# Low halves of the layer-A weights made by a negated ScalarE copy and an accumulating GpSimd DMA instead of a VectorE subtraction

A Trainium2 kernel in raw Bass, reviewed for correctness before it was run.

## The reference

~~~python
import jax, jax.numpy as jnp
from jax import lax
import numpy as np
D_MODEL = 1024
BATCH = 1
SEQ = 512
DEPTH = 2
EXPAND = 2
E_WIDTH = EXPAND * D_MODEL
CONV_W = 3
CHUNK = 128
SG_HEADS = 8
SG_HEAD_DIM = E_WIDTH // SG_HEADS
N_MIXERS = 2
N_A = (DEPTH + 1) // 2
N_B = DEPTH // 2
EPS = 1e-6
kernel_name = "hybrid_shortconv_gmlp_adaln_encoder"
def _rmsnorm(x, g):
    xf = x.astype(jnp.float32)
    y = xf * lax.rsqrt(jnp.mean(xf * xf, axis=-1, keepdims=True) + EPS)
    return (y * g.astype(jnp.float32)).astype(x.dtype)
def _layernorm(x, g, b):
    xf = x.astype(jnp.float32)
    mu = jnp.mean(xf, axis=-1, keepdims=True)
    var = jnp.mean(jnp.square(xf - mu), axis=-1, keepdims=True)
    y = (xf - mu) * lax.rsqrt(var + EPS)
    return (y * g.astype(jnp.float32) + b.astype(jnp.float32)).astype(x.dtype)
def _modulation(c, w_mod, b_mod):
    m = jax.nn.silu(c) @ w_mod + b_mod
    shift, scale, gate = jnp.split(m, 3, axis=-1)
    return shift[:, None, :], scale[:, None, :], gate[:, None, :]
def _short_conv_mixer(h, w_in, w_conv, w_out):
    proj = h @ w_in
    z, bg, cg, xh = jnp.split(proj, 4, axis=-1)
    y = cg * xh
    yp = jnp.pad(y, ((0, 0), (1, 1), (0, 0)))
    y = (yp[:, :-2] * w_conv[:, 0] + yp[:, 1:-1] * w_conv[:, 1]
         + yp[:, 2:] * w_conv[:, 2])
    y = bg * y * jax.nn.silu(z)
    return y @ w_out
def _spatial_gating_mixer(h, w_in, ln_g, ln_b, w_s, b_s, w_out):
    bsz, s, _ = h.shape
    proj = h @ w_in
    z = proj[..., :E_WIDTH]
    uv = jax.nn.gelu(proj[..., E_WIDTH:], approximate=False)
    u, v = jnp.split(uv, 2, axis=-1)
    v = _layernorm(v, ln_g, ln_b)
    vc = v.reshape(bsz, s // CHUNK, CHUNK, SG_HEADS, SG_HEAD_DIM)
    sv = jnp.einsum('gpq,bnqge->bnpge', w_s, vc) + b_s.T[None, None, :, :, None]
    sv = sv.reshape(bsz, s, E_WIDTH)
    y = u * sv * jax.nn.silu(z)
    return y @ w_out
def setup_inputs(seed: int = 0) -> dict:
    key = jax.random.key(seed)
    ks = jax.random.split(key, 16)
    f32 = jnp.float32
    D, E = D_MODEL, E_WIDTH
    x = jax.random.normal(ks[0], (BATCH, SEQ, D), f32)
    c = jax.random.normal(ks[1], (BATCH, D), f32)
    norm_g = 1.0 + 0.05 * jax.random.normal(ks[2], (DEPTH, D), f32)
    w_mod = 0.2 * D ** -0.5 * jax.random.normal(ks[3], (DEPTH, D, 3 * D), f32)
    b_mod = 0.02 * jax.random.normal(ks[4], (DEPTH, 3 * D), f32)
    a_w_in = D ** -0.5 * jax.random.normal(ks[5], (N_A, D, 4 * E), f32)
    a_w_conv = CONV_W ** -0.5 * jax.random.normal(ks[6], (N_A, E, CONV_W), f32)
    a_w_out = E ** -0.5 * jax.random.normal(ks[7], (N_A, E, D), f32)
    b_w_in = D ** -0.5 * jax.random.normal(ks[8], (N_B, D, 3 * E), f32)
    b_ln_g = 1.0 + 0.05 * jax.random.normal(ks[9], (N_B, E), f32)
    b_ln_b = 0.02 * jax.random.normal(ks[10], (N_B, E), f32)
    b_w_s = CHUNK ** -0.5 * jax.random.normal(ks[11], (N_B, SG_HEADS, CHUNK, CHUNK), f32)
    b_b_s = 1.0 + 0.1 * jax.random.normal(ks[12], (N_B, SG_HEADS, CHUNK), f32)
    b_w_out = E ** -0.5 * jax.random.normal(ks[13], (N_B, E, D), f32)
    final_g = 1.0 + 0.05 * jax.random.normal(ks[14], (D,), f32)
    return {"x": x, "c": c, "norm_g": norm_g, "w_mod": w_mod, "b_mod": b_mod,
            "a_w_in": a_w_in, "a_w_conv": a_w_conv, "a_w_out": a_w_out,
            "b_w_in": b_w_in, "b_ln_g": b_ln_g, "b_ln_b": b_ln_b,
            "b_w_s": b_w_s, "b_b_s": b_b_s, "b_w_out": b_w_out,
            "final_g": final_g}
def reference(x, c, norm_g, w_mod, b_mod, a_w_in, a_w_conv, a_w_out,
              b_w_in, b_ln_g, b_ln_b, b_w_s, b_b_s, b_w_out, final_g):
    for i in range(DEPTH):
        shift, scale, gate = _modulation(c, w_mod[i], b_mod[i])
        h = _rmsnorm(x, norm_g[i]) * (1.0 + scale) + shift
        j = i // N_MIXERS
        if i % N_MIXERS == 0:
            y = _short_conv_mixer(h, a_w_in[j], a_w_conv[j], a_w_out[j])
        else:
            y = _spatial_gating_mixer(h, b_w_in[j], b_ln_g[j], b_ln_b[j],
                                      b_w_s[j], b_b_s[j], b_w_out[j])
        x = x + gate * y
    return _rmsnorm(x, final_g)
_drawn_inputs = setup_inputs
def setup_inputs(seed=0):
    import zlib
    import numpy as np
    out = dict(_drawn_inputs(seed))
    spreads = {}
    factors = {'norm_g': 5.288, 'b_mod': 3.064, 'b_ln_g': 45.952, 'b_ln_b': 189.746, 'b_b_s': 23.921}
    for name, (base, spread) in spreads.items():
        noise = np.random.default_rng([zlib.crc32(name.encode()), seed]).standard_normal(out[name].shape)
        drawn = base * np.exp(spread * noise) if base else spread * noise
        out[name] = __import__('jax').numpy.asarray(drawn.astype(out[name].dtype))
    for name, factor in factors.items():
        out[name] = (out[name] * factor).astype(out[name].dtype)
    return out
~~~

## The kernel before

This version passed the check below.

Parts that the change does not touch are left out, as marked.

~~~python
from contextlib import ExitStack
import numpy as np
import concourse.bass as bass
from concourse import mybir
F32 = mybir.dt.float32
F32R = mybir.dt.float32r
ACT = mybir.ActivationFunctionType
ALU = mybir.AluOpType
P = 128
D = 1024
S = 512
E = 2048
KD = D // P
KE = E // P
NCH = S // P
HALF = S // 2
EPS = 1e-6
SLOT = 1024
RING = 4
N_RSQRT = 6
X_STEPS = KD + 2 + 1
SQUARES = KD + 2
SQ_STEPS = 1 + 6 + 2
SQ_START = 5
DIRECT = (3, 5)
FREE = 2
WARM = (15, 3, 12)
WARM_END = 8
LEAD = 3
PAIRS = KE // 2
DPAIRS = KD // 2
W_AOUT = 8 * PAIRS
W_BV = W_AOUT + 4 * DPAIRS
W_BUZ = W_BV + 16
W_BOUT = W_BUZ + 4 * PAIRS
W_END = W_BOUT + 4 * DPAIRS
Q_END = 4 * DPAIRS + 4 * PAIRS + W_END
Q_MINUS_W = Q_END - W_END
START_ORDER = (["s0"] * 4 + [0] + ["s1"] * 4 + [2, 1] + ["s2"] * 4 + [3] + ["s3"] * 4
               + [5, 4, "m0", 6, "m1", 7, "m2", "m3", 8, 9, 10])
S_AT = [[q for q, what in enumerate(START_ORDER) if what == f"s{kp}"] for kp in range(4)]
CUT_ORDER = [what for what in START_ORDER if not isinstance(what, str)]
Q_START = len(START_ORDER)
A_ORDER = ["m0", 0, 1, "m1", 2, 3, "m2", 4, "m3", 5, 6, 7]
A_MOD_AT = [A_ORDER.index(f"m{k}") for k in range(4)]
A_W_AT = [A_ORDER.index(k) for k in range(8)]
A_Q0 = Q_START - len(A_ORDER)
C_NORM = 0
C_BMOD = C_NORM + 2 * KD
C_C = C_BMOD + 6 * KD
C_LNG = C_C + KD
C_LNB = C_LNG + KE
C_FG = C_LNB + KE
C_CONV = C_FG + KD
N_COL = C_CONV + 3 * KE
def build(nc, stream, xt, cols_d, wst_d, bs_d, out):
    ctx = ExitStack()
    with ctx:
        def sb(name, shape, dt=F32):
            return ctx.enter_context(nc.sbuf_tensor(name, shape, dt))
        def sem(name):
            return ctx.enter_context(nc.semaphore(name))
        raw = sb("raw", [P, RING, SLOT])
        w_hi = sb("w_hi", [P, RING, SLOT], F32R)
        w_lo = sb("w_lo", [P, RING, SLOT], F32R)
        x = sb("x", [P, KD, S])
        h_hi = sb("h_hi", [P, KD, S], F32R)
# ... lines 68 to 93 left out
        pp = [ctx.enter_context(nc.psum_tensor(f"pp{b}", [P, S], F32)) for b in range(4)]
        p_aux = ctx.enter_context(nc.psum_tensor("p_aux", [P, 4, S], F32))
        p_small, p_rstd = p_aux[:, 0, :], p_aux[:, 1, :]
        p_pair = [p_aux[:, 2 + u, :] for u in range(2)]
        landed = [sem(f"landed{j}") for j in range(RING)]
        consumed = sem("consumed")
        hi_cut = sem("hi_cut")
        blocks = sem("blocks")
        cols_in, x_in, ws_in, bs_in = sem("cols_in"), [sem(f"x_in{k}") for k in range(4)], sem("ws_in"), sem("bs_in")
        consts = sem("consts")
        sc_ready = sem("sc_ready")
        acc_used = sem("acc_used")
        ws_hi_cut, ws_cut = sem("ws_hi_cut"), sem("ws_cut")
        rs_summed = sem("rs_summed")
        sq_ready = sem("sq_ready")
        sq_odd = sem("sq_odd")
        direct_done = sem("direct_done")
        sq_added = sem("sq_added")
        stat_sum, var_ready, power_ready = sem("stat_sum"), sem("var_ready"), sem("power_ready")
        half_done = sem("half_done")
        diag_ready, rstd_bc = sem("diag_ready"), sem("rstd_bc")
        rstd_copied = sem("rstd_copied")
        amp_ready = sem("amp_ready")
        h_scaled = sem("h_scaled")
        h_made, h_hi_cut, h_cut = sem("h_made"), sem("h_hi_cut"), sem("h_cut")
        cg_ready, xh_used, sz_ready, bg_used = sem("cg_ready"), sem("xh_used"), sem("sz_ready"), sem("bg_used")
        y_cut = sem("y_cut")
        x_updated = sem("x_updated")
        v_gelu, v_cut = sem("v_gelu"), sem("v_cut")
        u_gelu = sem("u_gelu")
        vn_cut, sv_done, sv_used = sem("vn_cut"), sem("sv_done"), sem("sv_used")
        z_silu = sem("z_silu")
        out_ready, out_sent = sem("out_ready"), sem("out_sent")
        dve_step = sem("dve_step")
        def q_round(q):
            return 16 * (q // RING + 1)
        ALL = slice(0, S)
        halves = [slice(0, HALF), slice(HALF, S)]
        def x_squared(k):
            return tmp[:, k, :] if k < 4 else (rs_bc, bs_bc)[k // 2 - 2][:, S * (k % 2):S * (k % 2 + 1)]
        def last_bank(layer, half):
            return 2 * ((layer + 1 + half) % 2)
        def v_bank(st):
            return pp[(st + 2) % 4]
        p_half = [p_rstd, p_pair[0]]
        free_at_start = {"act": [sz_ready, u_gelu, z_silu], "pe": [sv_done, blocks],
                         "dve": [bg_used, y_cut, x_updated, v_cut]}
        block = ctx.enter_context(nc.Block())
        @block.sync
        def _(sp):
            sp.dma_start(cols[:, :], cols_d[:, :]).then_inc(cols_in, 16)
            for k in range(4):
                sp.dma_start(x[:, 2 * k:2 * k + 2, :], xt[:, 2 * k:2 * k + 2, :]).then_inc(x_in[k], 16)
            for q in range(RING):
                sp.dma_start(raw[:, q, :], stream[q, :, :]).then_inc(landed[q], 16)
            with sp.Fori(1, Q_END // RING) as r:
                for j in range(RING):
                    sp.wait_ge(consumed, RING * r + (j - RING + 1))
                    sp.dma_start(raw[:, j, :], stream[RING * r + j, :, :]).then_inc(landed[j], 16)
            for n in range(KD):
                half, k = n // DPAIRS, 2 * (n % DPAIRS)
                sp.wait_ge(out_ready, 2 * n + 2)
                at = slice(HALF * half, HALF * (half + 1))
                sp.dma_start(out[:, k:k + 2, at], x[:, k:k + 2, at]).then_inc(out_sent, 16)
            sp.wait_ge(out_sent, 16 * KD)
        @block.gpsimd
        def _(pool):
            pool.memset(ident[:, :], 0.0).then_inc(consts, 1)
            pool.memset(ones[:, :], 1.0).then_inc(consts, 1)
            pool.wait_ge(consts, 2)
            pool.affine_select(out=ident[:, :], in_=ident[:, :], compare_op=ALU.not_equal, fill=1.0, base=0,
                               pattern=[[-1, P]], channel_multiplier=1).then_inc(consts, 1)
            pool.memset(minus_half[:, :], -0.5).then_inc(consts, 1)
            pool.wait_ge(consts, 4)
            for n, k in enumerate((3, 5)):
                pool.wait_ge(sq_ready, k + 1)
                if n:
                    pool.wait_ge(sq_odd, n)
                pool.tensor_tensor(work[:, 0, :], work[:, 0, :] if n else x_squared(1), x_squared(k),
                                   ALU.add).then_inc(sq_odd, 1)
            for k in range(N_RSQRT):
                pool.wait_ge(var_ready, k + 1)
                pool.tensor_tensor(rstd[:, :], variance[:, :], minus_half[:, :], ALU.pow).then_inc(power_ready, 1)
                if k == 0:
                    pool.wait_ge(rstd_copied, 1)
                    for kp in range(1, DPAIRS + 2):
                        if kp > 1:
                            kt = 2 * kp - 3
                            pool.wait_ge(h_hi_cut, kt + 1)
                            pool.wait_ge(h_cut, kt)
                            pool.tensor_tensor(h_lo[:, kt, :], tmp[:, kt % 4, :], h_hi[:, kt, :].bitcast(F32),
                                               ALU.subtract).then_inc(h_cut, 1)
                        for kt in (2 * kp, 2 * kp + 1):
                            if kt < KD:
                                if kt >= 4:
                                    pool.wait_ge(h_cut, kt - 3)
                                pool.tensor_tensor(tmp[:, kt % 4, :], x[:, kt, :], work[:, 1, :],
                                                   ALU.mult).then_inc(h_scaled, 1)
                if k in (0, 2):
                    pool.wait_ge(stat_sum, k + 1)
                    pool.memset(ssum[:, :], 0.0).then_inc(sq_added, 1)
        @block.scalar
        def _(act):
            for s in free_at_start["act"]:
                act.sem_inc(s, FREE)
            def cut_hi(w, slot, land, first=False):
                act.wait_ge(landed[slot[1]], land)
                if not first:
                    act.wait_ge(blocks, 2 * w - (2 * LEAD - FREE))
                act.activation(w_hi[:, slot[0], :], raw[:, slot[1], :], ACT.Copy).then_inc(hi_cut, 1)
            def cut_hi_start(w):
                q = START_ORDER.index(w)
                cut_hi(w, (w % 4, q % 4), q_round(q), first=w < LEAD)
            def cut_hi_late(n, s):
                w = s + LEAD
                cut_hi(4 * n + w, (w % 4, w % 4), 16 * (n + Q_MINUS_W // 4 + w // 4 + 1))
            def h_tiles(layer, done, tiles, at):
                for k in tiles:
                    act.wait_ge(h_scaled, done + k + 1)
                    act.activation(tmp[:, k % 4, at], tmp[:, k % 4, at], ACT.Identity,
                                   scale=amp[:, KD * layer + k:KD * layer + k + 1],
                                   bias=mod[:, 3 * KD * layer + k:3 * KD * layer + k + 1]).then_inc(h_made, 1)
                    act.wait_ge(h_made, done + k + 1)
                    act.activation(h_hi[:, k, at], tmp[:, k % 4, at], ACT.Copy).then_inc(h_hi_cut, 1)
            act.wait_ge(cols_in, 16)
            act.activation(silu_c[:, :], cols[:, C_C:C_C + KD], ACT.Silu).then_inc(sc_ready, 1)
            for k in range(KD):
                act.wait_ge(x_in[k // 2], 16)
                act.activation(x_squared(k), x[:, k, :], ACT.Square).then_inc(sq_ready, 1)
            for kp, before, after in ((0, [0], [2]), (1, [1], []), (2, [3], [5]), (3, [4], [6])):
                if kp == 0:
                    act.wait_ge(consts, 3)
                    act.wait_ge(power_ready, 1)
                    act.wait_ge(sq_added, SQ_START)
                    for st in range(2):
                        ins = act.activation(work[:, 0, P * st:P * (st + 1)], ident[:, :], ACT.Copy,
                                             scale=rstd[:, st:st + 1])
                    ins.then_inc(diag_ready, 1)
                    cut_hi_start(0)
                    act.wait_ge(h_scaled, 2)
                    act.activation(work[:, 1, :], p_rstd[:, :], ACT.Copy).then_inc(rstd_copied, 1)
                if kp:
                    for w in before:
                        cut_hi_start(w)
                act.wait_ge(amp_ready, kp + 1)
                h_tiles(0, 0, (2 * kp, 2 * kp + 1), ALL)
                for w in after:
                    cut_hi_start(w)
            act.dma_start(rs_bc[:, :], wst_d[:, :]).then_inc(ws_in, 16)
            act.dma_start(bs_bc[:, :], bs_d[:, :]).then_inc(bs_in, 16)
            for u in range(2):
                act.wait_ge(blocks, FREE + 9)
                act.wait_ge(h_cut, KD)
                act.activation(tmp[:, 2 + u, :], pp[u][:, :], ACT.Copy).then_inc(cg_ready, 1)
            cut_hi_start(7)
            cut_hi_start(8)
            for u in range(2):
                act.wait_ge(blocks, FREE + 10 + u + 1)
                act.activation(tmp[:, u, :], p_pair[u][:, :], ACT.Silu).then_inc(sz_ready, 1)
            cut_hi_start(9)
            cut_hi_start(10)
            with act.Fori(1, PAIRS) as i:
                for s in range(8):
                    q = A_Q0 + A_W_AT[s]
                    cut_hi(8 * i + (s + LEAD), ((s + LEAD) % 4, q % 4), 48 * i + q_round(q))
                    if s == 2:
                        act.wait_ge(y_cut, 2 * i + FREE)
                        for u in range(2):
                            act.wait_ge(blocks, 16 * i + (FREE + 2 + u + 1))
                            act.activation(tmp[:, 2 + u, :], pp[u][:, :], ACT.Copy).then_inc(cg_ready, 1)
                    if s == 6:
                        for u in range(2):
                            act.wait_ge(blocks, 16 * i + (FREE + 10 + u + 1))
                            act.activation(tmp[:, u, :], pp[u][:, :], ACT.Silu).then_inc(sz_ready, 1)
            def square_x(layer, j):
                for u in range(2):
                    act.wait_ge(x_updated, 2 * j + (X_STEPS * layer + FREE + u + 2))
                    act.wait_ge(sq_added, 2 * j + (SQ_START + SQ_STEPS * layer + 1))
                    act.activation(tmp[:, 2 + u, :], x[:, bass.ds(2 * j + u, 1), :], ACT.Square).then_inc(sq_ready, 1)
            def square_half(layer, half):
                for u in range(2):
                    act.wait_ge(x_updated, X_STEPS * layer + FREE + 1 + 6 + 2 * half + u + 1)
                    if half == 1:
                        act.wait_ge(stat_sum, 2 * layer + 2)
                    act.activation(work[:, 1, HALF * u:HALF * (u + 1)], x[:, 6 + u, halves[half]],
                                   ACT.Square).then_inc(sq_ready, 1)
            act.wait_ge(ws_in, 16)
            act.activation(ws[:, :, 0, :], rs_bc[:, :].rearrange("q (h p) -> q h p", p=P),
                           ACT.Copy).then_inc(ws_hi_cut, 1)
            act.wait_ge(consts, 3)
            act.activation(ones_r[:, :], ones[:, :], ACT.Copy).then_inc(ws_hi_cut, 1)
            with act.Fori(0, DPAIRS - 1) as j:
                for s in range(4):
                    cut_hi_late(j + W_AOUT // 4, s)
                square_x(0, j)
            act.wait_ge(rs_summed, 1)
            for n in range(2):
                act.activation(rs_bc[:, n * S:(n + 1) * S], p_pair[n][:, :], ACT.Copy).then_inc(sv_used, 1)
            last = W_AOUT // 4 + DPAIRS - 1
            cut_hi_late(last, 0)
# ... lines 294 to 314 left out
            v_gelus(0, (2, 3), lambda st: (blocks, FREE + 2 * W_BV + 6 + st - 1))
            with act.Fori(1, 4) as c:
                for s in range(4):
                    cut_hi_late(c + W_BV // 4, s)
                act.wait_ge(v_cut, 4 * c + FREE)
                v_gelus(c, range(NCH), lambda st: (blocks, 8 * c + (FREE + 2 * W_BV + 6 + st // 2 + 1)))
            with act.Fori(0, PAIRS) as i:
                for s in range(4):
                    cut_hi_late(i + W_BUZ // 4, s)
# ... lines 324 to 329 left out
                for u in range(2):
                    act.wait_ge(blocks, 8 * i + (FREE + 2 * W_BUZ + 6 + u + 1))
                    act.activation(tmp[:, u, :], pp[u][:, :], ACT.Silu).then_inc(z_silu, 1)
            with act.Fori(0, DPAIRS - 1) as j:
                for s in range(4):
                    cut_hi_late(j + W_BOUT // 4, s)
# ... lines 336 to 340 left out
        def _(pe):
            for s in free_at_start["pe"]:
                pe.sem_inc(s, FREE)
            def unit(out, stationary, rhs_hi, rhs_lo, kts, first, last):
                for n, kt in enumerate(kts):
# ... lines 346 to 350 left out
            def weights(ring, u, width=256):
                return lambda n: tuple(a[:, ring, width * n + P * u:width * n + P * (u + 1)] for a in (w_hi, w_lo))
            def rows(a, at=ALL):
                return lambda kt: a[:, kt, at]
# ... lines 355 to 357 left out
            def mod_columns(pairs, used, begun=False):
                pe.wait_ge(consumed, used)
                for col, parts in pairs:
                    for n, part in enumerate(parts):
# ... lines 362 to 382 left out
            def direct_columns():
                for n, kt in enumerate(DIRECT):
                    q = S_AT[0][kt // 2]
                    pe.wait_ge(landed[q % 4], q_round(q))
                    for t in range(4):
                        at = S * (kt % 2) + P * t
                        mm = pe.matmul(p_small[:, t:t + 1], raw[:, q % 4, at:at + P], silu_c[:, kt:kt + 1],
                                       start=n == 0 and t == 0, stop=False, skip_group_check=True)
                    mm.then_inc(direct_done, 1)
# ... lines 392 to 404 left out
            for kp in range(4):
                w = (0, 1, 3, 4)[kp]
                pe.wait_ge(consumed, START_ORDER.index(w) + 1)
                def part(b, u, n, stationary, moving, start, stop):
                    at = slice(S * n + P * (2 * b + u), S * n + P * (2 * b + u + 1))
                    return pe.matmul(pp[2 * b + u][:, :], stationary[:, w % 4, at], moving[:, 2 * kp + n, :],
                                     start=start, stop=stop)
                for n in range(2):
                    k = 2 * kp + n
                    if k == 0:
                        pe.wait_ge(h_hi_cut, 1)
                        for s in (w_hi, w_lo):
                            for b in range(2):
                                for u in range(2):
                                    part(b, u, n, s, h_hi, s is w_hi, False)
                    pe.wait_ge(h_cut, k + 1)
                    for b in range(2):
                        for u in range(2):
                            if k:
                                part(b, u, n, w_hi, h_hi, False, False)
                                part(b, u, n, w_lo, h_hi, False, False)
                            mm = part(b, u, n, w_hi, h_lo, False, k == KD - 1)
                        if n == 1:
# ... lines 428 to 430 left out
                w = (2, 5)[kp // 2]
                pe.wait_ge(consumed, START_ORDER.index(w) + 1)
                for u in range(2):
                    for n in range(2):
                        k = 2 * kp + n
                        at = slice(256 * (k % 4) + P * u, 256 * (k % 4) + P * (u + 1))
                        mm = unit(p_pair[u][:, :], lambda _: (w_hi[:, w % 4, at], w_lo[:, w % 4, at]),
                                  rows(h_hi), rows(h_lo), (k,), k == 0, k == KD - 1)
                    if kp % 2:
                        mm.then_inc(blocks, 1)
            pe.wait_ge(xh_used, 2)
            for w in (6, 7):
                pe.wait_ge(consumed, START_ORDER.index(w) + 1)
                for u in range(2):
                    unit(pp[2 + u][:, :], weights(w % 4, u), rows(h_hi), rows(h_lo), range(4 * (w - 6), 4 * (w - 5)),
# ... lines 446 to 448 left out
            pe.wait_ge(sz_ready, 2 + FREE)
            with pe.Fori(1, PAIRS) as i:
                for s in range(8):
                    q = A_Q0 - 12 + A_W_AT[s + 8 - LEAD] if s < LEAD else A_Q0 + A_W_AT[s - LEAD]
                    pe.wait_ge(consumed, 12 * i + (q + 1))
                    if s == 0:
                        pe.wait_ge(sz_ready, 2 * i + FREE)
# ... lines 456 to 464 left out
                    if s in (4, 6):
                        n = s // 2 - 2
                        group_columns(n, 12 * i + (A_Q0 + A_MOD_AT[2 * n + 1] + 1))
            def out_slot(layer, w0, j, s):
                pe.wait_ge(consumed, 4 * j + (w0 + s + Q_MINUS_W + 1))
                pe.wait_ge(y_cut, KE * layer + 4 * (s + 1) + FREE)
            def out_product(layer, w0, j):
# ... lines 472 to 514 left out
            for half in range(2):
# ... lines 516 to 519 left out
                for s in range(4):
                    pe.wait_ge(consumed, W_BV + s + Q_MINUS_W + 1)
                    for n in range(2):
                        pe.wait_ge(h_cut, KD * (1 + half) + 2 * s + n + 1)
# ... lines 524 to 532 left out
                if half == 0:
                    mm.then_inc(half_done, 2)
            with pe.Fori(1, 4) as c:
                for s in range(4):
                    pe.wait_ge(consumed, 4 * c + (W_BV + s + Q_MINUS_W + 1))
                    for st in range(NCH):
                        if s == 0:
# ... lines 540 to 544 left out
            pe.wait_ge(v_gelu, 14)
            with pe.Fori(0, PAIRS) as i:
                for s in range(4):
                    pe.wait_ge(consumed, 4 * i + (W_BUZ + s + Q_MINUS_W + 1))
                    if s == 0:
                        pe.wait_ge(u_gelu, 2 * i + FREE)
# ... lines 551 to 570 left out
            pe.wait_ge(u_gelu, KE + FREE)
            with pe.Fori(0, DPAIRS - 1) as j:
                out_product(1, W_BOUT, j)
            pe.wait_ge(z_silu, KE + FREE)
# ... lines 575 to 580 left out
        def _(dve):
            for s in free_at_start["dve"]:
                dve.sem_inc(s, FREE)
            dve.sem_inc(x_updated, 1)
            at = [0]
            def step(ins):
# ... lines 587 to 591 left out
            def loop(start, end, steps, body):
                base = at[0]
                with dve.Fori(start, end) as i:
                    at[0] = i * steps + (base - start * steps)
                    body(i)
                at[0] = base + (end - start) * steps
            def f32(ap):
                return ap.bitcast(F32)
            def cut_lo(n, slot):
                dve.wait_ge(hi_cut, n)
                dve.tensor_tensor(w_lo[:, slot[0], :], raw[:, slot[1], :], f32(w_hi[:, slot[0], :]),
                                  ALU.subtract).then_inc(consumed, 1)
            def cut_lo_start(w):
                cut_lo(CUT_ORDER.index(w) + 1, (w % 4, START_ORDER.index(w) % 4))
            def cut_lo_late(n, s):
                w = s + LEAD
                cut_lo(4 * n + (w + 1), (w % 4, w % 4))
            start_at = [None, 0]
            def start_tile(kp, kt):
                q, n = S_AT[kp][kt // 2], kt % 2
                a, w = acc[:, kp % 2, :], raw[:, q % 4, S * n:S * (n + 1)]
                if n == 0:
                    dve.wait_ge(landed[q % 4], q_round(q))
                if kt:
                    dve.wait_ge(*start_at)
                    ins = dve.scalar_tensor_tensor(out=a, in0=w, scalar=silu_c[:, kt:kt + 1], in1=a,
                                                   op0=ALU.mult, op1=ALU.add)
                else:
                    ins = dve.tensor_scalar(a, w, silu_c[:, kt:kt + 1], None, ALU.mult)
                if n == 0:
                    start_at[:] = dve_step, step(ins)
                else:
                    ins.then_inc(consumed, 1)
                    start_at[:] = consumed, q + 1
            def release(n):
                dve.wait_ge(direct_done, n + 1)
                dve.sem_inc(consumed, 1)
            def start_tiles(kp, *kts):
                for kt in kts:
                    start_tile(kp, kt)
            def mod_slot(rq, land, half, buf, used, wait_acc=None):
# ... lines 633 to 635 left out
                if half:
                    dve.wait_ge(consumed, used)
                for n in range(4):
                    kt = 4 * half + n
                    w = raw[:, rq, 256 * n:256 * (n + 1)]
                    a = acc[:, buf, 0:256]
                    if kt == 0:
                        ins = dve.tensor_scalar(a, w, silu_c[:, kt:kt + 1], None, ALU.mult)
                    else:
                        if n:
                            after(at[0])
                        ins = dve.scalar_tensor_tensor(out=a, in0=w, scalar=silu_c[:, kt:kt + 1], in1=a,
                                                       op0=ALU.mult, op1=ALU.add)
                    if n < 3:
                        step(ins)
                    else:
                        ins.then_inc(consumed, 1)
            def add_squares(layer, ready, n, src, where):
                dve.wait_ge(sq_ready, ready + (KD + SQUARES * layer))
                dve.wait_ge(sq_added, n + (SQ_START + SQ_STEPS * layer))
                dve.tensor_tensor(ssum[:, where], ssum[:, where], src, ALU.add).then_inc(sq_added, 1)
            def rsqrt(k, src, scale, n):
                dve.tensor_scalar(variance[:, 0:n], src, scale, EPS, ALU.mult, ALU.add).then_inc(var_ready, 1)
            def diagonals(k, n, first):
                dve.wait_ge(power_ready, k)
# ... lines 661 to 665 left out
                ins.then_inc(diag_ready, 1)
            def scale_pair(kp, scale, where):
                for k in (2 * kp, 2 * kp + 1):
                    dve.tensor_tensor(tmp[:, k % 4, where], x[:, k, where], scale, ALU.mult).then_inc(h_scaled, 1)
            def cut_h_pair(done, kp, where):
                for k in (2 * kp, 2 * kp + 1):
# ... lines 672 to 676 left out
            for n, k in enumerate((2, 4, 6, 7)):
# ... lines 678 to 680 left out
                dve.tensor_tensor(ssum[:, :], ssum[:, :] if n else x_squared(0), x_squared(k),
                                  ALU.add).then_inc(sq_added, 1)
            dve.wait_ge(sc_ready, 1)
            start_tiles(0, 0)
            dve.wait_ge(sq_odd, 2)
            dve.wait_ge(sq_added, 4)
            dve.tensor_tensor(ssum[:, :], ssum[:, :], work[:, 0, :], ALU.add).then_inc(sq_added, 1)
            start_tiles(0, 1)
            dve.wait_ge(stat_sum, 1)
# ... lines 690 to 702 left out
            for kp in range(4):
# ... lines 704 to 707 left out
                n = step(dve.scalar_tensor_tensor(out=amp[:, k:k + 2], in0=p_small[:, 4 * kp:4 * kp + 2], scalar=1.0,
                                                  in1=cols[:, C_BMOD + KD + k:C_BMOD + KD + k + 2],
                                                  op0=ALU.add, op1=ALU.add))
                m = step(dve.tensor_tensor(mod[:, k:k + 2], p_small[:, 4 * kp + 2:4 * kp + 4],
                                           cols[:, C_BMOD + k:C_BMOD + k + 2], ALU.add))
                after(m)
                dve.tensor_tensor(amp[:, k:k + 2], amp[:, k:k + 2], cols[:, C_NORM + k:C_NORM + k + 2],
# ... lines 715 to 717 left out
                if kp < 3:
                    start_tiles(kp + 1, *((0, 1) if kp in (0, 2) else (0,)))
                cut_h_tile(0, 2 * kp, ALL)
                if kp < 3:
                    start_tiles(kp + 1, *((2, 3) if kp in (0, 2) else (1, 2, 3)))
                if kp < 3:
                    start_tiles(kp + 1, 4, 5, 6, 7)
                if kp % 2 == 0:
                    cut_lo_start((2, 5)[kp // 2])
            def group_slot(i, k):
                if isinstance(i, int):
                    q = START_ORDER.index(f"m{k}")
                    mod_slot(q % 4, q_round(q), k % 2, k // 2, q, 4 if k % 2 == 0 else None)
                else:
                    q = A_Q0 + A_MOD_AT[k]
                    mod_slot(q % 4, 48 * i + q_round(q), k % 2, k // 2, 12 * i + q,
                             2 * i + (3 + k // 2) if k % 2 == 0 else None)
            def convolve(i, u, n, t):
                w = cols[:, bass.ds(2 * i + (C_CONV + KE * t + u), 1)]
                if t == 1:
                    dve.wait_ge(xh_used, 2 * i + (u + 1))
                    return step(dve.tensor_scalar(work[:, u, :], tmp[:, 2 + u, :], w, None, ALU.mult))
                after(n)
                to, fro = ((1, S), (0, S - 1)) if t == 0 else ((0, S - 1), (1, S))
                return step(dve.scalar_tensor_tensor(out=work[:, u, to[0]:to[1]], in0=tmp[:, 2 + u, fro[0]:fro[1]],
                                                     scalar=w, in1=work[:, u, to[0]:to[1]],
                                                     op0=ALU.mult, op1=ALU.add))
            def layer_a(i):
                first = isinstance(i, int)
                def cut(s):
                    if first:
                        cut_lo_start(s + LEAD)
                    else:
                        q = A_Q0 + A_W_AT[s]
                        cut_lo(8 * i + (s + LEAD + 1), ((s + LEAD) % 4, q % 4))
                if not first:
                    group_slot(i, 0)
                    cut(0)
                    cut(1)
                    group_slot(i, 1)
                    cut(2)
                    cut(3)
                    group_slot(i, 2)
                else:
                    group_slot(i, 0)
                    cut(3)
                    group_slot(i, 1)
                for u in range(2):
                    dve.wait_ge(cg_ready, 2 * i + (u + 1))
                    dve.wait_ge(blocks, 16 * i + (FREE + (10 if first else 6 + u + 1)))
                    dve.tensor_tensor(tmp[:, 2 + u, :], tmp[:, 2 + u, :], pp[2 + u][:, :],
                                      ALU.mult).then_inc(xh_used, 1)
                cut(4)
                n = [convolve(i, u, None, 1) for u in range(2)]
                n = [convolve(i, u, n[u], 0) for u in range(2)]
                n = [convolve(i, u, n[u], 2) for u in range(2)]
                if first:
                    group_slot(i, 2)
                group_slot(i, 3)
                cut(5)
                cut(6)
                for u in range(2):
                    after(n[u])
                    dve.wait_ge(sz_ready, 2 * i + (FREE + u + 1))
                    n[u] = step(dve.tensor_tensor(work[:, u, :], work[:, u, :], tmp[:, u, :], ALU.mult))
                cut(7)
                for u in range(2):
                    after(n[u])
# ... lines 786 to 789 left out
                step(dve.tensor_tensor(mod[:, bass.ds(4 * i + 16, 4)], p_small[:, 0:4],
                                       cols[:, bass.ds(4 * i + (C_BMOD + 16), 4)], ALU.add))
            def cut_y(i, made, base):
                n = []
# ... lines 794 to 801 left out
            layer_a(0)
            loop(1, PAIRS, 4 * 3 + 3 * 2 + 2 + 2 + 1, layer_a)
            def gate(layer, k):
                c = 3 * KD * layer + 2 * KD
                return mod[:, bass.ds(k + c, 1)] if not isinstance(k, int) else mod[:, c + k:c + k + 1]
            def update_x(layer, j):
                for u in range(2):
# ... lines 809 to 811 left out
                    dve.scalar_tensor_tensor(out=xa, in0=pp[2 * layer + u][:, :], scalar=gate(layer, 2 * j + u), in1=xa,
                                             op0=ALU.mult, op1=ALU.add).then_inc(x_updated, 1)
                for u in range(2):
                    add_squares(layer, 2 * j + (u + 1), 2 * j + (u + 1), tmp[:, 2 + u, :], ALL)
            def update_half(layer, half):
                w = (W_AOUT, W_BOUT)[layer]
                for u in range(2):
# ... lines 819 to 823 left out
                    dve.scalar_tensor_tensor(out=xa, in0=pp[last_bank(layer, half) + u][:, 0:HALF],
                                             scalar=gate(layer, 6 + u), in1=xa,
                                             op0=ALU.mult, op1=ALU.add).then_inc(x_updated, 1)
                    if u == 0 and layer == 1:
                        add_half(layer, half)
# ... lines 829 to 837 left out
            dve.scalar_tensor_tensor(
                out=amp[:, KD:2 * KD], in0=mod[:, 4 * KD:5 * KD], scalar=1.0,
                in1=cols[:, C_NORM + KD:C_NORM + 2 * KD], op0=ALU.add, op1=ALU.mult)
            with dve.Fori(0, DPAIRS - 1) as j:
                for s in range(4):
                    cut_lo_late(j + W_AOUT // 4, s)
# ... lines 844 to 914 left out
            def layer_b_uz(i):
# ... lines 916 to 921 left out
                for st in range(NCH):
                    src_hi, src_lo = (a[:, bass.ds(2 * i, 2), P * st:P * (st + 1)] for a in (y_hi, y_lo))
                    n.append(step(dve.scalar_tensor_tensor(out=vt[:, :, st, :], in0=f32(src_hi),
                                                           scalar=mv[:, st, 0:1], in1=f32(src_lo),
                                                           op0=ALU.subtract, op1=ALU.add)))
                for st in range(NCH):
                    after(n[st])
# ... lines 929 to 938 left out
                for u in range(2):
                    n.append(step(dve.scalar_tensor_tensor(
                        out=term[:, u, :], in0=rs_bc[:, bass.ds(P * i, P)],
                        scalar=cols[:, bass.ds(2 * i + (C_LNB + u), 1)], in1=bs_bc[:, bass.ds(P * i, P)],
                        op0=ALU.mult, op1=ALU.add)))
                cut_lo_late(i + W_BUZ // 4, 2)
                dve.wait_ge(vn_cut, 4 * i + 4)
# ... lines 946 to 948 left out
                for u in range(2):
# ... lines 950 to 952 left out
                    n[u] = step(dve.scalar_tensor_tensor(out=out[u], in0=mixed[u][:, :, 0, :], scalar=gain[u], in1=tb,
                                                         op0=ALU.mult, op1=ALU.add))
                for u in range(2):
                    after(n[u])
                    dve.scalar_tensor_tensor(out=out[u], in0=mixed[u][:, :, 1, :], scalar=gain[u], in1=out[u],
                                             op0=ALU.mult, op1=ALU.add).then_inc(sv_used, 1)
                n = []
                for u in range(2):
# ... lines 961 to 968 left out
                cut_y(i, dve_step, n[0] - 1)
            loop(0, PAIRS, 4 + 4 + 2 + 2 + 2 + 2 + 2, layer_b_uz)
            dve.sem_inc(x_updated, 1)
            with dve.Fori(0, DPAIRS - 1) as j:
# ... lines 973 to 1025 left out
def kernel(x, c, norm_g, w_mod, b_mod, a_w_in, a_w_conv, a_w_out, b_w_in, b_ln_g, b_ln_b, b_w_s, b_b_s, b_w_out,
# ... lines 1027 to 1041 left out
    args = [nc.dram_tensor(f"in_{n}", v.shape, F32, kind="ExternalInput").ap() for n, v in arrays.items()]
    out = nc.dram_tensor("out_t", (P, KD, S), F32, kind="ExternalOutput").ap()
# ... lines 1044 to 1047 left out
~~~

## The change

VectorE is loaded in the layer-A loop, and its `raw - w_hi` subtraction for each weight slot is moved elsewhere. ScalarE writes `w_lo = -raw` rounded to float32r, which is `-w_hi`. A GpSimd DMA then adds the same stream slot from DRAM onto it, leaving `raw - w_hi`. VectorE only waits for that DMA and raises `consumed`, so SP and PE keep their existing waits.

~~~diff
--- before.py
+++ after.py
@@ -124,8 +124,10 @@
         vn_cut, sv_done, sv_used = sem("vn_cut"), sem("sv_done"), sem("sv_used")
         z_silu = sem("z_silu")
         out_ready, out_sent = sem("out_ready"), sem("out_sent")
         dve_step = sem("dve_step")
+        neg_cut = sem("neg_cut")
+        lo_in = [sem(f"lo_in{j}") for j in range(RING)]
         def q_round(q):
             return 16 * (q // RING + 1)
         ALL = slice(0, S)
         halves = [slice(0, HALF), slice(HALF, S)]
@@ -191,8 +193,14 @@
                                                    ALU.mult).then_inc(h_scaled, 1)
                 if k in (0, 2):
                     pool.wait_ge(stat_sum, k + 1)
                     pool.memset(ssum[:, :], 0.0).then_inc(sq_added, 1)
+                if k == 0:
+                    with pool.Fori(1, PAIRS) as i:
+                        for s in range(8):
+                            pool.wait_ge(neg_cut, 8 * i + (s + 1 - 8))
+                            pool.dma_start(w_lo[:, (s + LEAD) % 4, :], stream[12 * i + (A_Q0 + A_W_AT[s]), :, :],
+                                           accum_op=ALU.add).then_inc(lo_in[(s + LEAD) % 4], 16)
         @block.scalar
         def _(act):
             for s in free_at_start["act"]:
                 act.sem_inc(s, FREE)
@@ -255,8 +263,9 @@
             with act.Fori(1, PAIRS) as i:
                 for s in range(8):
                     q = A_Q0 + A_W_AT[s]
                     cut_hi(8 * i + (s + LEAD), ((s + LEAD) % 4, q % 4), 48 * i + q_round(q))
+                    act.activation(w_lo[:, (s + LEAD) % 4, :], raw[:, q % 4, :], ACT.Copy, scale=-1.0).then_inc(neg_cut, 1)
                     if s == 2:
                         act.wait_ge(y_cut, 2 * i + FREE)
                         for u in range(2):
                             act.wait_ge(blocks, 16 * i + (FREE + 2 + u + 1))
@@ -747,10 +756,10 @@
                 def cut(s):
                     if first:
                         cut_lo_start(s + LEAD)
                     else:
-                        q = A_Q0 + A_W_AT[s]
-                        cut_lo(8 * i + (s + LEAD + 1), ((s + LEAD) % 4, q % 4))
+                        dve.wait_ge(lo_in[(s + LEAD) % 4], 32 * i + (16 * (s // 4 + 1) - 32))
+                        dve.sem_inc(consumed, 1)
                 if not first:
                     group_slot(i, 0)
                     cut(0)
                     cut(1)
~~~

## The check

The check is the build for the chip, then a run in the instruction-level simulator with its race detector on. The run must end, and the outputs must be finite and agree with the reference within bounds. The ways it can end:

A. it passes
B. a data race: two accesses to the same memory (SBUF, PSUM or DRAM) that nothing orders, a PSUM bank conflict among them
C. a semaphore race: a wait that different increments can meet, or an increment or clear that is not ordered with a wait and can change what the wait sees
D. deadlock or hang: instructions wait on each other for ever, whether the build finds the cycle, the simulator stops, or the run times out
E. NaN or inf turns up in an output or on the way
F. wrong values: finite, but they differ from the reference by more than the check allows
G. a read of memory that was never written or still holds another tile's data, or an access out of bounds
H. the build refuses the kernel: no space, an operand or instruction that the hardware rules do not allow, or a check of the builder such as low-precision accumulation
I. the chip stops the program with an error

## The review, before the run

**Order of `consumed` (least trusted).** Before, every `consumed` increment in this loop was attached to a VectorE engine instruction: `ins.then_inc(consumed, 1)` in `mod_slot`, and the `tensor_tensor` in `cut_lo`. Those complete in order, so count q+1 meant that slots 0 to q were finished. Now `cut(s)` is `dve.wait_ge(lo_in[...])` then `dve.sem_inc(consumed, 1)`, which computes nothing. The Trainium skill's PSUM page says that semaphore ops run on the sequencer, which waits for earlier instructions to be dispatched, not completed.

Take i = 1, where `A_Q0` = 31 - 12 = 19.
- Slot m0 is q = 31, and cuts 0 and 1 are q = 32 and 33. `consumed` stands at 31.
- `group_slot(i, 0)` issues four operations; only the last raises `consumed`. Nothing waits for that last one before `cut(0)`.
- If `lo_in[3]` already holds 16, the `sem_inc` can take `consumed` to 32 while the last operation still reads `raw[:, 3, 768:1024]`.
- SP waits for 32 before it loads q = 35 into the same ring slot 3. Either increment can meet that wait.

`lo_in` depends on ScalarE, GpSimd and the DMA, not on m0, so it gives no order. The next `dve.wait_ge(consumed, used)`, in `group_slot(i, 1)`, needs 34 and comes after both bare increments. The same shape recurs at m1 → `cut(2)`, m2 → `cut(4)` and m3 → `cut(5)`. The DMA's latency probably hides this in time, but no edge orders it. The older `release` also uses a bare increment; its call sites are not shown, so it does not prove the pattern safe.

**`w_lo` reuse.** The negated copy follows `cut_hi`, whose wait is `blocks >= 2*w - 4`. For w = 11 that is 18: two for each of w = 0 to 7, plus FREE. Slot 3's last reader, w = 7, is therefore done. Safe.

**`w_hi` visibility to PE.** VectorE no longer waits on `hi_cut` here. The later ScalarE instruction's `neg_cut` covers the earlier hi copy by in-order completion. The old code relies on the same for `diag_ready`. Safe.

**Counts.** `neg_cut` rises 8 × 7 = 56; GpSimd's last wait is 8·7 + 8 - 8 = 56. Each `lo_in` gets two DMAs of 16 per trip; the waits are 16 and 32 at i = 1, and 208 and 224 at i = 7. The next DMA on a slot follows the previous one's wait through PE, `blocks`, ScalarE and `neg_cut`. `hi_cut` is still raised, so the absolute waits in `cut_lo_late` hold.

**Indices.** `stream[12*i + (A_Q0 + A_W_AT[s])]` runs up to 84 + 19 + 11 = 114, below `Q_END` = 192. It is the q that ScalarE reads from `raw`, since 12i is a multiple of 4.

**Deadlock.** GpSimd enters its loop after the first statistics and its `ssum` memset. Its next rsqrt is for layer 1, after layer A. ScalarE does not wait on the new semaphores. No new cycle found.

**Uninitialised data and numerics.** ScalarE writes the whole slot before the accumulate reads it. `ACT.Copy` with a scale is already used for the diagonals. Symmetric rounding makes the copy exactly `-w_hi`, so adding raw gives the former low part. A DMA model that rounded the source to float32r before adding would leave zero.

**Build.** The Trainium skill's DMA page puts both accumulate and the cast into float32r on the GpSimd path, and the DMA is issued there. Whether the two may be combined in one DMA is not shown, so some risk of refusal remains.

Chances: A 0.29, B 0.11, C 0.38, D 0.03, E 0.01, F 0.06, G 0.01, H 0.10, I 0.01.

Forecast: C.

## The result

The version failed with a semaphore race.

~~~text
SemaphoreRace: DVE (I-2884) increments semaphore 104:consumed from 32 to 33 and is not ordered after SP (I-3784)'s wait for it >= 32, which can be met by DVE (I-2878) (incremented it to 32) and also by this update: on hardware the wait may pass after either.
~~~

## The repair

A later version passed the same check. Against the failing version:

~~~diff
--- before.py
+++ after.py
@@ -119,19 +119,19 @@
         cg_ready, xh_used, sz_ready, bg_used = sem("cg_ready"), sem("xh_used"), sem("sz_ready"), sem("bg_used")
         y_cut = sem("y_cut")
         x_updated = sem("x_updated")
         v_gelu, v_cut = sem("v_gelu"), sem("v_cut")
         u_gelu = sem("u_gelu")
         vn_cut, sv_done, sv_used = sem("vn_cut"), sem("sv_done"), sem("sv_used")
         z_silu = sem("z_silu")
         out_ready, out_sent = sem("out_ready"), sem("out_sent")
         dve_step = sem("dve_step")
-        neg_cut = sem("neg_cut")
+        neg_cut, lo_begun = sem("neg_cut"), sem("lo_begun")
         lo_in = [sem(f"lo_in{j}") for j in range(RING)]
         def q_round(q):
             return 16 * (q // RING + 1)
         ALL = slice(0, S)
         halves = [slice(0, HALF), slice(HALF, S)]
         def x_squared(k):
             return tmp[:, k, :] if k < 4 else (rs_bc, bs_bc)[k // 2 - 2][:, S * (k % 2):S * (k % 2 + 1)]
         def last_bank(layer, half):
             return 2 * ((layer + 1 + half) % 2)
@@ -192,19 +192,20 @@
                                 pool.tensor_tensor(tmp[:, kt % 4, :], x[:, kt, :], work[:, 1, :],
                                                    ALU.mult).then_inc(h_scaled, 1)
                 if k in (0, 2):
                     pool.wait_ge(stat_sum, k + 1)
                     pool.memset(ssum[:, :], 0.0).then_inc(sq_added, 1)
                 if k == 0:
                     with pool.Fori(1, PAIRS) as i:
                         for s in range(8):
                             pool.wait_ge(neg_cut, 8 * i + (s + 1 - 8))
-                            pool.dma_start(w_lo[:, (s + LEAD) % 4, :], stream[12 * i + (A_Q0 + A_W_AT[s]), :, :],
+                            pool.sem_inc(lo_begun, 1)
+                            pool.dma_start(w_lo[:, (s + LEAD) % 4, :].bitcast(F32), raw[:, (A_Q0 + A_W_AT[s]) % 4, :],
                                            accum_op=ALU.add).then_inc(lo_in[(s + LEAD) % 4], 16)
         @block.scalar
         def _(act):
             for s in free_at_start["act"]:
                 act.sem_inc(s, FREE)
             def cut_hi(w, slot, land, first=False):
                 act.wait_ge(landed[slot[1]], land)
                 if not first:
                     act.wait_ge(blocks, 2 * w - (2 * LEAD - FREE))
@@ -752,19 +753,19 @@
                                                      scalar=w, in1=work[:, u, to[0]:to[1]],
                                                      op0=ALU.mult, op1=ALU.add))
             def layer_a(i):
                 first = isinstance(i, int)
                 def cut(s):
                     if first:
                         cut_lo_start(s + LEAD)
                     else:
                         dve.wait_ge(lo_in[(s + LEAD) % 4], 32 * i + (16 * (s // 4 + 1) - 32))
-                        dve.sem_inc(consumed, 1)
+                        dve.engine_nop().then_inc(consumed, 1)
                 if not first:
                     group_slot(i, 0)
                     cut(0)
                     cut(1)
                     group_slot(i, 1)
                     cut(2)
                     cut(3)
                     group_slot(i, 2)
                 else:
~~~

## Which parts matter

Each of these was run through the same check:

- only the part of the repair at lines 128 to 128 (from `neg_cut = sem("neg_cut")`) of the failing version: failed with a semaphore race, as before
- only the part of the repair at lines 761 to 761 (from `dve.sem_inc(consumed, 1)`) of the failing version: passed the check

## Why

**The fault.** In loop trips, `cut(s)` became two lines:

- `dve.wait_ge(lo_in[(s + LEAD) % 4], 32 * i + (16 * (s // 4 + 1) - 32))`
- `dve.sem_inc(consumed, 1)`

Before the change, `consumed` was raised here by the `tensor_tensor` in `cut_lo`, an engine instruction queued behind the previous VectorE work. A bare `sem_inc` is executed by the sequencer, so it need not wait for an engine instruction that is already dispatched.

**The arithmetic.** `START_ORDER` has 31 entries, so `A_Q0` is 31 - 12 = 19. At i = 1 the slot m0 is q = 31, and `cut(0)` releases q = 32. The 31 start slots leave `consumed` at 31. The last operation of `group_slot(i, 0)` takes it to 32 through `ins.then_inc(consumed, 1)`, and the `sem_inc` in `cut(0)` takes it to 33. By these values they are I-2878 and I-2884.

SP waits with `sp.wait_ge(consumed, RING * r + (j - RING + 1))`. The value 32 belongs to r = 8, j = 3, the load of q = 35 into ring slot 3, where m0's data lies.

Nothing between the two increments waits for the first. `cut(0)` waits only for `lo_in[3]` to reach 16. That needs the ScalarE copies of q = 32 and the GpSimd DMA, none of which waits for m0. If the `sem_inc` lands first, it makes the 32 itself and SP passes while m0's last operation is still outstanding. That is the message: the wait for 32 can be met by I-2878 "and also by this update".

The code has the same shape at m1 before `cut(2)`, m2 before `cut(4)` and m3 before `cut(5)`. The tool printed only the first case.

**The repair.** The line `dve.engine_nop().then_inc(consumed, 1)` removes the race. Applied alone to the failing version, it passed. The increment now belongs to an instruction that goes to VectorE's engine behind m0's last operation, so the check again sees the increment ordered after that operation, without the subtraction's work. The wait on `lo_in` still stands in front of it. The increment moved from the sequencer to the engine's in-order queue, and the check accepts that order.

**The other lines.**

- Declaring `lo_begun` alone failed as before.
- `pool.sem_inc(lo_begun, 1)`, the `.bitcast(F32)` and the change of source from `stream` to `raw` are not needed to pass. The run with only the `engine_nop` line kept the DMA from `stream` into the float32r tile, and it built and agreed with the reference.
- No wait on `lo_begun` is shown. What these lines gain is not settled.

**Not settled.** No run shows whether the other three places would have been reported in turn. An explicit wait for m0's count before the bare `sem_inc` should also order the two; not run.

## On a chip

It could do harm: the Trainium skill's PSUM page says a sequencer increment can fire while earlier engine work is still in flight, so SP could begin overwriting `raw[:, 3, 768:1024]` under m0's last operation, though the DMA's own latency may hide that. The code suggests a nearer danger after m1, where an early `cut(2)` could bring `consumed` to the 35 passed to `group_columns` before m1's last accumulation is finished. The same page names a drain as the standalone barrier, since it waits for the engine to go fully idle; whether an `engine_nop` raises its semaphore only after the work in front of it has completed is not shown. No chip run is shown.

## The review in hindsight

The review was right, and to the instruction. The deciding step was to stop treating `consumed` as a plain count and ask what each increment is attached to: "`lo_in` depends on ScalarE, GpSimd and the DMA, not on m0, so it gives no order." It then worked i = 1 through and named the same pair of increments and the same SP wait for 32 that the tool reported.

It also refused to take the older bare increment in `release` as proof that the pattern is safe, since the call sites are not shown.

Two points could be added. It followed the early count only to SP. PE reads `consumed` as well, and the threshold of 35 for `group_columns` at i = 1 could be met by `cut(2)` ahead of m1's last operation. Its doubts about the build and about rounding inside the DMA were fair to leave open; the run of the single repaired line shows that neither fails this check, though not whether the DMA rounds.

## What to carry to other kernels

When work moves off an engine and only its semaphore increment stays behind, look at what carries that increment. A bare semaphore op is not ordered behind engine instructions already dispatched, so a counter shared with engine-attached increments can reach a value by the wrong one. Check whether the increment goes through the engine's queue, as with the `engine_nop` that passed here, or whether a wait on the earlier increment stands before it; for a chip, check also that the carrier signals only after the earlier work has completed, as a drain does. Matching totals do not show this fault: every count here was right.
